# A change to a kernel

A Trainium2 kernel in raw Bass. Each change is traced through the code before it is run; then its result is given, and at the end why.

## The inputs

From the reference program:

~~~python
D_MODEL = 1024
BATCH = 1
SEQ = 256
DEPTH = 2
DEC_BATCH = 1
DEC_SEQ = 2048
PAST_LEN = 256
GRID_W = 64
HEAD_DIM = 64
N_GROUPS = 4
GROUP_W = D_MODEL // N_GROUPS
A_HEADS = GROUP_W // HEAD_DIM
A_KV = max(1, A_HEADS // 2)
B_HEADS = GROUP_W // HEAD_DIM
C_HEADS = GROUP_W // HEAD_DIM
D_HEADS = GROUP_W // HEAD_DIM
WINDOW = 128
QBLK = 128
NA_ROWS = 8
NA_COLS = 16
NA_QCOLS = 16
NA_KCOLS = 32
NCB = GRID_W // NA_QCOLS
CHUNK = 64
ROPE_BASE = 10000.0
EPS = 1e-6
NEG = -1e30
LB_FLOOR = 1e-30
IN_WIDTHS = (GROUP_W, A_KV * HEAD_DIM, A_KV * HEAD_DIM, GROUP_W,
             GROUP_W, GROUP_W, GROUP_W, GROUP_W,
             GROUP_W, GROUP_W, GROUP_W, GROUP_W,
             GROUP_W, GROUP_W, GROUP_W, GROUP_W, GROUP_W)
IN_WIDTH = sum(IN_WIDTHS)
kernel_name = 'hybrid_diffusion_parallel_heads_step'
_drawn_inputs = setup_inputs
def setup_inputs(seed: int = 0) -> dict:
    key = jax.random.key(seed)
    ks = jax.random.split(key, 20)
    nrm = jax.random.normal
    f32 = jnp.float32
    ret_init = jnp.log(2.0 ** (5.0 + jnp.arange(C_HEADS, dtype=f32)) - 1.0)
    return {
        'x_prompt': nrm(ks[0], (BATCH, SEQ, D_MODEL), f32),
        'x_sample': nrm(ks[1], (DEC_BATCH, DEC_SEQ, D_MODEL), f32),
        'c': nrm(ks[2], (DEC_BATCH, D_MODEL), f32),
        'cache_win_k': nrm(ks[3], (DEC_BATCH, DEPTH, PAST_LEN, A_KV, HEAD_DIM), f32),
        'cache_win_v': nrm(ks[4], (DEC_BATCH, DEPTH, PAST_LEN, A_KV, HEAD_DIM), f32),
        'cache_na_k': nrm(ks[5], (DEC_BATCH, DEPTH, PAST_LEN, B_HEADS, HEAD_DIM), f32),
        'cache_na_v': nrm(ks[6], (DEC_BATCH, DEPTH, PAST_LEN, B_HEADS, HEAD_DIM), f32),
        'state_ret': nrm(ks[7], (DEC_BATCH, DEPTH, 2, C_HEADS, HEAD_DIM, HEAD_DIM), f32),
        'state_hgrn': nrm(ks[8], (DEC_BATCH, DEPTH, 2, D_HEADS, HEAD_DIM, HEAD_DIM), f32),
        'c_ctx': nrm(ks[9], (D_MODEL,), f32),
        'w_ada': nrm(ks[10], (DEPTH, D_MODEL, 3 * D_MODEL), f32) * D_MODEL ** -0.5,
        'b_ada': nrm(ks[11], (DEPTH, 3 * D_MODEL), f32) * 0.02,
        'g_pre': 1.0 + 0.02 * nrm(ks[12], (DEPTH, D_MODEL), f32),
        'g_post': 1.0 + 0.02 * nrm(ks[13], (DEPTH, D_MODEL), f32),
        'w_in': nrm(ks[14], (DEPTH, D_MODEL, IN_WIDTH), f32) * D_MODEL ** -0.5,
        'w_out': nrm(ks[15], (DEPTH, D_MODEL, D_MODEL), f32) * D_MODEL ** -0.5,
        'attn_sink': nrm(ks[16], (DEPTH, A_HEADS), f32) * 0.5,
        'na_rpb': nrm(ks[17], (DEPTH, B_HEADS, 2 * NA_ROWS - 1, 2 * NA_COLS - 1), f32) * 0.1,
        'ret_decay_logit': ret_init[None, None, :] + 0.1 * nrm(ks[18], (DEPTH, 2, C_HEADS), f32),
        'hgrn_lb_logit': nrm(ks[19], (DEPTH, 2, D_HEADS * HEAD_DIM), f32) * 0.5,
    }
def setup_inputs(seed=0):
    import zlib
    import numpy as np
    out = dict(_drawn_inputs(seed))
    spreads = {}
    factors = {'state_hgrn': 8.0, 'g_post': 3.558, 'attn_sink': 8.0, 'na_rpb': 8.0}
    for name, (base, spread) in spreads.items():
        noise = np.random.default_rng([zlib.crc32(name.encode()), seed]).standard_normal(out[name].shape)
        drawn = base * np.exp(spread * noise) if base else spread * noise
        out[name] = __import__('jax').numpy.asarray(drawn.astype(out[name].dtype))
    for name, factor in factors.items():
        out[name] = (out[name] * factor).astype(out[name].dtype)
    return out
~~~

## The kernel

This version passes the check below. Parts that the changes do not touch are left out, as marked.

~~~python
from contextlib import ExitStack
import numpy as np
import concourse.bass as bass
from concourse import mybir
F32 = mybir.dt.float32
BF16 = mybir.dt.bfloat16
ALU = mybir.AluOpType
ACT = mybir.ActivationFunctionType
AX_X = mybir.AxisListType.X
P = 128
D_MODEL = 1024
KC = D_MODEL // P
DEPTH = 2
CTX, LAT, PAST = 256, 2048, 256
CT = CTX // P
NT = (CTX + LAT) // P
HD = 64
HEADS = 4
GW = HEADS * HD
IN_W = 4096
GRP = 512
NG = IN_W // GRP
ROW_W = IN_W + 2 * GW
NP = NT // 2
D_MAT, D_ROW, D_KEY, D_PAIR, D_W = 0, 4 * P, 8 * P, 8 * P + 8, 8 * P + 12
# ... lines 26 to 32 left out
LEVELS = 7
SLOTS = LEVELS - 1
# ... lines 35 to 38 left out
ROW_KIND = (0, 1, 1, 2)
COL_KIND = (0, 1, 1, 2)
KEY_COL = (0, 8, 24, 32)
# ... lines 42 to 44 left out
BAND_W = 15 * 32
BAND_N = 3 * 16 * HEADS * BAND_W
C_AQ, C_AK, C_AV, C_AG = 0, 256, 384, 512
# ... lines 48 to 53 stand in the diff
    before = t[:, None] < t[None, :]
    cols = {"ident": np.eye(P)}
    cols["window"] = np.where(np.abs(t[:, None] + P - np.arange(3 * P)[None, :]) <= WINDOW, 0.0, NEG)
    ahead = t[None, :] - t[:, None]
    cols["dist_f"] = np.maximum(ahead, 0)
    cols["dist_b"] = np.maximum(-ahead, 0)
    cols["keep_f"] = (ahead >= 0) * HD ** -0.5
    cols["keep_b"] = (ahead <= 0) * HD ** -0.5
    cols["row_f"] = np.broadcast_to(t[None, :] + 1.0, (P, P))
# ... lines 63 to 82 stand in the diff
    j, i = t % 64, np.arange(64)
    for lv in range(SLOTS):
        s = 2 ** lv
        same = (j[:, None] // (2 * s)) == (i[None, :] // (2 * s))
        keep[:, lv] = same & ((j[:, None] // s) % 2 != (i[None, :] // s) % 2)
# ... lines 88 to 90 left out
    at, parts = {}, []
# ... lines 92 to 94 left out
        at[name] = (n, n + a.shape[1])
# ... lines 96 to 103 left out
    for half, place in enumerate((pos // GRID_W, pos % GRID_W)):
# ... lines 105 to 113 left out
class Steps:
    def __init__(self, eng, sem, base):
        self.eng, self.sem, self.base, self.n = eng, sem, base, 0
    def mark(self, ins):
        ins.then_inc(self.sem, 1)
        self.n += 1
    def wait(self):
        self.eng.wait_ge(self.sem, self.base + self.n)
BAND_LOADS = DEPTH * (9 + 1 + 9)
class Own:
    def __init__(self, eng, sem):
        self.eng, self.sem, self.n = eng, sem, 0
    def mark(self, ins):
        ins.then_inc(self.sem, 1)
        self.n += 1
    def wait(self):
        self.eng.wait_ge(self.sem, self.n)
def need(eng, sem, value):
    if value > 0:
        eng.wait_ge(sem, value)
BACK = [CT - 1 - i for i in range(CT)] + [NT + CT - 1 - i for i in range(CT, NT)]
PROJ_ORDER = {
# ... lines 136 to 141 left out
SILU_COLS = {1: GW, 3: GW, 5: GRP, 6: GRP, 7: GW}
# ... lines 143 to 167 left out
PIECES = count_pieces()
# ... lines 169 to 198 left out
        self.turned = self.by_act = self.by_dve = self.weighed = 0
        self.k_in, self.q_in = [0] * 4, [0] * 2
        self.units = self.tiles = self.keys = 0
def count_attention(names, near_of, preps_of, k_inc, q_inc):
    made = {}
    n = Counts()
    for l in range(DEPTH):
        for name in names:
# ... lines 207 to 225 left out
            for slot in range(-2, 2 * NT + 1):
# ... lines 227 to 240 left out
                if slot >= 1:
                    tau = (slot - 1) // 2
                    for f, _ in enumerate(fills_of(p.near(tau) + CT)):
                        use(("t", slot - 1, f), f % 2 == 0)
                        n.weighed += 1
                        p.weighed[slot - 1, f] = n.weighed
            p.keys = list(p.key_at)
# ... lines 248 to 266 stand in the diff
    (x_all, cond_in, cwk, cwv, cnk, cnv, st_ret, st_hgrn, w_ada, b_ada, g_pre, g_post, w_in, w_out,
     sink_in, rpb_in, decay_in, lb_in, table_in, rope_in) = ins
    streams, out_wk, out_wv, out_nk, out_nv, out_ret, out_hgrn = outs
    rows = nc.dram_tensor("projected", (NT * P, ROW_W), F32, kind="Internal").ap()
    mixed = nc.dram_tensor("mixed", (NT * P, D_MODEL), F32, kind="Internal").ap()
    gate_row = nc.dram_tensor("gate_row", (2, D_MODEL), F32, kind="Internal").ap()
    decays = nc.dram_tensor("decays", (P, DEPTH, D_W), F32, kind="Internal").ap()
    bands = nc.dram_tensor("bands", (DEPTH * BAND_N,), F32, kind="Internal").ap()
# ... lines 275 to 277 left out
    def sb(stack, name, shape, dt=F32):
        return stack.enter_context(nc.sbuf_tensor(name, shape, dt))
    def sem(name):
        return arena.enter_context(nc.semaphore(name))
# ... lines 282 to 284 left out
        return bass.AP(tensor=dram.tensor, offset=(CTX + row * GRID_W + col) * width + at,
                       ap=[[GRID_W * width, n_rows], [width, n_cols], [1, n]])
    ident = sb(arena, "ident", [P, P])
# ... lines 288 to 295 left out
    stat = sb(arena, "stat", [P, 2, 8])
    ps = arena.enter_context(nc.psum_tensor("ps", [P, 8, GRP], F32))
    STAGES = 6
    (MODULATE, PROJECT, WIN, NEI, REST, HGRN) = range(STAGES)
# ... lines 300 to 308 left out
        a.out_t = sb(s, f"{name}_out_t", [P, 2, GW])
# ... lines 310 to 314 left out
    with ExitStack() as s:
# ... lines 316 to 355 left out
        with ExitStack() as s2:
# ... lines 357 to 381 left out
            hg.bed = sb(s2, "hg_bed", [P, 2, GW + 2])
            after = sb(s2, "after", [P, P])
# ... lines 384 to 413 stand in the diff
    lb_loaded = sem("lb_loaded")
    setup = sem("setup")
# ... lines 416 to 419 left out
    mod_ready = sem("mod_ready")
    gate_out = sem("gate_out")
# ... lines 422 to 428 stand in the diff
    proj_done = sem("proj_done")
    exp_ready = sem("exp_ready")
# ... lines 431 to 436 left out
    mx_in, xo_in = pair("mx_in"), pair("xo_in")
    y_done, yr_ready, y_ready, y_stored = sem("y_done"), sem("yr_ready"), sem("y_ready"), pair("y_stored")
    def gate(eng, l, stage):
        eng.drain().then_inc(stage_done, 1)
        eng.wait_ge(stage_done, (l * STAGES + stage + 1) * 5)
# ... lines 442 to 447 left out
    scored, nm_ready, e_ready, weighed, out_ready = (
        sem(x) for x in ("scored", "nm_ready", "e_ready", "weighed", "attention_ready"))
# ... lines 450 to 452 left out
    for a, name in ((ret, "ret"), (hg, "hg")):
        (a.bk_ready, a.bkv_done, a.bs_ready, a.kf_ready, a.kv_done, a.sf_ready, a.var_ready, a.r_ready, a.out_ready, a.n_step) = (
            sem(f"{name}_{x}") for x in ("bk_ready", "bkv_done", "bs_ready", "kf_ready", "kv_done", "sf_ready", "var_ready",
                                         "r_ready", "out_ready", "n_step"))
        a.s_in, a.s_saved, a.clear, a.tab_in, a.p_done, a.p_ready, a.o_done = (
            sem(f"{name}_{x}") for x in ("s_in", "s_saved", "clear", "tab_in", "p_done", "p_ready", "o_done"))
        a.b_in, a.raw_in, a.val_in = pair(f"{name}_b_in"), pair(f"{name}_raw_in"), pair(f"{name}_val_in")
    ret.stored, ret.gate_in = pair("ret_stored"), pair("ret_gate_in")
# ... lines 461 to 469 stand in the diff
    def piece_out(eng, p):
# ... lines 471 to 478 left out
    def load_w(sp, l, g):
        src = w_in[l].rearrange("(k p) n -> p k n", p=P)
        if g >= 2:
            sp.wait_ge(proj_done, W_USED[l, g - 2])
        if g < NG - 1:
            sp.dma_start(w_sb[:, g % 2], src[:, :, g * GRP:(g + 1) * GRP]).then_inc(w_loaded[g % 2], 16)
# ... lines 485 to 489 left out
    TURN_BANK, OUT_BANK = 6, 7
# ... lines 491 to 494 left out
    def tok(t):
        return bass.ds(t * P, P)
# ... lines 497 to 506 left out
    def _(sp):
        def cols(name, part=P):
            a, b = AT[name]
            return table_in[0:part, a:b]
# ... lines 511 to 522 left out
        for l in range(DEPTH):
# ... lines 524 to 671 left out
            def load_ret_gate(j):
                u, b = l * NT + j, j % 2
                if j >= 2:
                    sp.wait_ge(ret.out_ready, u - 1)
                sp.dma_start(ret.raw[:, b, 3 * GW:4 * GW], rows[tok(j), C_CG:C_CG + GW]).then_inc(ret.gate_in[b], 16)
            load_back_ret(0)
            load_back_ret(1)
            for m in range(BACK_SLOTS):
# ... lines 680 to 685 left out
                if 0 <= m - FORE + 1 < NT:
# ... lines 687 to 718 stand in the diff
                    if t >= 2:
                        sp.wait_ge(y_ready, l * NT + t - 1)
                    sp.dma_start(xo_t[:, t % 2], x_all[tok(t), :] if l == 0 else streams[l, tok(t), :]).then_inc(xo_in[t % 2], 16)
            gate(sp, l, HGRN)
    @block.gpsimd
    def _(pool):
# ... lines 725 to 728 left out
        pool.dma_start(decays, dec_new[:, :, :]).then_inc(dec_out, 16)
# ... lines 730 to 744 left out
        for l in range(DEPTH):
# ... lines 746 to 802 left out
            def rope_ret(j):
                u, b = l * NT + j, j % 2
                x, src, tab = ret.x[:, b], ret.raw[:, b, 0:2 * GW], ret.rope_t[:, b]
# ... lines 806 to 811 left out
                for s in range(2):
                    other = src.rearrange("p (h f s n) -> p h f s n", f=2, s=2, n=HD // 4)[:, :, :, 1 - s, :]
# ... lines 814 to 844 left out
            pool.wait_ge(ret.sf_ready, (l + 1) * NT)
# ... lines 846 to 850 left out
            pool.wait_ge(ret.s_saved, 64 * (l + 1))
            pool.wait_ge(hg.s_saved, 64 * l + 32)
# ... lines 853 to 865 stand in the diff
    @block.tensor
    def _(pe):
        pe.wait_ge(consts_in, 48)
        pe.wait_ge(setup, SETUP_DVE)
        for l in range(DEPTH):
            for n in range(KC):
                pe.wait_ge(wa_in[n % 2], 16 * (l * (KC // 2) + n // 2 + 1))
# ... lines 873 to 904 left out
            dense = project("first")
# ... lines 906 to 913 left out
            for a in (win, nei):
                plan = ATT[l, a.name]
                dense = project(a.name)
# ... lines 917 to 919 left out
                def prep(slot):
# ... lines 921 to 923 left out
                    for item in plan.preps[slot]:
                        if item[0] == "q":
# ... lines 926 to 930 left out
                            src, n = (a.q_rope if a is win else a.q_raw)[:, b], 2
                        else:
# ... lines 933 to 937 left out
                            src, n = (a.k_rope if a is win else a.k_raw)[:, k % 4], a.k_w // P
# ... lines 939 to 980 left out
                def turn(u, f):
                    use = plan.use["t", u, f]
                    if f == 0:
                        pe.wait_ge(e_ready, plan.unit + u + 1)
                    taken(pe, use.before)
                    for i, (hp, c) in enumerate(fills_of(plan.near(u // 2) + CT)[f]):
                        last = nc.tensor.transpose(ps[:, TURN_BANK, i * P:(i + 1) * P], a.e[:, u % 2, hp, c * P:(c + 1) * P], ident[:, :])
                    last.then_inc(turned_in, 1)
# ... lines 989 to 1042 left out
            def sums_to_end(table, lf, bank):
                nc.tensor.matmul(ps[:, bank, 0:GW], table[:, :], lf, start=True, stop=True)
                for g in range(2):
                    last = nc.tensor.matmul(ps[:, bank, GW + g:GW + g + 1], lf[:, g * P:(g + 1) * P], ones[:, :],
                                            start=True, stop=True)
                return last
# ... lines 1049 to 1072 left out
            def scores_ret(j):
# ... lines 1074 to 1078 left out
                for h in range(HEADS):
                    hp, g = h % 2, h // 2
                    rows_h = slice(hp * HD, (hp + 1) * HD)
# ... lines 1082 to 1084 left out
            def outputs_ret(j):
# ... lines 1086 to 1093 left out
                for h in range(HEADS):
                    hp, g = h % 2, h // 2
                    rows_h = slice(hp * HD, (hp + 1) * HD)
# ... lines 1097 to 1105 left out
            for m in range(BACK_SLOTS):
# ... lines 1107 to 1119 left out
                fill(2)
                if 0 <= j + 1 < NT:
# ... lines 1122 to 1167 stand in the diff
                    other = slice((1 - blk) * 64, (2 - blk) * 64)
# ... lines 1169 to 1178 stand in the diff
                hp, g = h % 2, h // 2
                rows_h = slice(hp * HD, (hp + 1) * HD)
                if h == 0:
                    need(pe, hg.gated, u)
                    pe.wait_ge(hg.kf_ready, u + 1)
                    pe.wait_ge(hg.val_in[b], 16 * (l * NP + t // 2 + 1))
                    need(pe, hg.sf_ready, u)
                    outer(hg.kd[:, b], hg.raw[:, b, 4 * GW:5 * GW], 1).then_inc(hg.kv_done, 1)
                else:
                    pe.wait_ge(hg.o_done, HEADS * u + h)
                pe.wait_ge(hg.p_ready, HEADS * u + h + 1)
# ... lines 1190 to 1205 stand in the diff
                            mm.then_inc(y_done, 1)
                        yield
# ... lines 1208 to 1233 stand in the diff
                        weigh(n - 1, h)
                        if h + 2 < HEADS:
                            weights(n - 1, h + 2)
                for _ in dense:
# ... lines 1238 to 1240 left out
    def _(act):
        nc.scalar.preload_act_table_set("natural_log_exp_and_others")
        act.wait_ge(consts_in, 48)
        nc.scalar.activation(cond_e[:, :, :], cond[:, :, :], ACT.Exp, scale=-1.0).then_inc(setup_act, 1)
        act.wait_ge(setup, SETUP_LB)
        nc.scalar.activation(lb_raw[:, :, :], lb_raw[:, :, :], ACT.Exp).then_inc(setup_act, 1)
# ... lines 1247 to 1270 left out
        own = Own(act, act_step)
        for l in range(DEPTH):
# ... lines 1273 to 1291 left out
            def take_piece(g, t):
# ... lines 1293 to 1296 left out
                bank, out = ps[:, p.bank, :], row_t[:, p.slot, :]
# ... lines 1298 to 1384 left out
            def norm_stats(a, t):
                u, st = l * NT + t, a.st[:, t % 2]
                steps = Steps(act, a.n_step, u)
# ... lines 1388 to 1397 left out
            def take_x(j):
                u, b = l * NT + j, j % 2
                act.wait_ge(ret.turned, u + 1)
                if j >= 2:
                    act.wait_ge(ret.p_done, u - 1)
                    act.wait_ge(ret.qd_ready, u - 1)
                nc.scalar.activation(ret.xT[:, b].rearrange("p k n -> p (k n)"), ps[:, 2, :], ACT.Copy).then_inc(ret.xT_ready, 1)
# ... lines 1405 to 1409 left out
            for m in range(BACK_SLOTS):
# ... lines 1411 to 1417 left out
                if 0 <= j + 1 < NT:
                    take_x(j + 1)
                if 0 <= j < NT:
                    square(j)
# ... lines 1422 to 1451 stand in the diff
                act.wait_ge(hg.tc_ready, HEADS * u + h + 1)
                need(act, hg.o_done, HEADS * u + h - 1)
                for blk in range(2):
                    at, other = slice(blk * 64, (blk + 1) * 64), slice((1 - blk) * 64, (2 - blk) * 64)
                    nc.scalar.activation(hg.p[at, h % 2, at], hg.tc[at, h % 2, :], ACT.Copy)
                    last = nc.scalar.activation(hg.p[at, h % 2, other], ps[at, 4 + h % 2, (SLOTS + 1) * 64:(SLOTS + 2) * 64],
                                                ACT.Copy)
                last.then_inc(hg.p_ready, 1)
            def y_rstd(t):
                u, b = l * NT + t, t % 2
# ... lines 1462 to 1490 stand in the diff
                if n >= 2:
                    y_rstd(n - 2)
            gate(act, l, HGRN)
    @block.vector
    def _(dve):
# ... lines 1496 to 1500 left out
        steps = Steps(dve, setup, 0)
        steps.mark(nc.vector.tensor_tensor(lbd[:, 0], lb_raw[:, 0], lb_raw[:, 1], ALU.max))
        steps.wait()
# ... lines 1504 to 1523 left out
        for d in range(DEPTH):
# ... lines 1525 to 1535 left out
            for hp in range(2):
                part = slice(hp * HD, (hp + 1) * HD)
                decay.mark(nc.vector.tensor_copy(lgp[part, :, :], lg[part, d].rearrange("p (a g h) -> p a g h", a=2, g=2)[:, :, :, hp]))
            dve.wait_ge(dec_act, at + 9)
            keys = dec_new[:, d, D_KEY:D_KEY + 2 * HEADS]
# ... lines 1541 to 1549 left out
        own = Own(dve, dve_step)
        for l in range(DEPTH):
# ... lines 1552 to 1856 left out
            gate(dve, l, REST)
# ... lines 1858 to 1886 stand in the diff
                need(dve, hg.tc_ready, HEADS * u + h)
                n = SLOTS + 1
                own.mark(nc.vector.tensor_tensor(hg.w[:, :, :].rearrange("p s n -> p (s n)"), ps[:, 4 + h % 2, 0:n * 64],
                                                 keep[:, :, :].rearrange("p s n -> p (s n)"), ALU.mult))
                own.wait()
                need(dve, hg.p_ready, HEADS * u + h - 1)
                nc.vector.tensor_reduce(hg.tc[:, h % 2, :], hg.w[:, :, :].rearrange("p s n -> p n s"), AX_X, ALU.add
                                        ).then_inc(hg.tc_ready, 1)
            def outputs_hg(t):
                b, u, c = t % 2, l * NT + t, 0 if t < CT else 1
                dve.wait_ge(hg.kv_done, u + 1)
                dve.wait_ge(hg.o_done, HEADS * (u + 1))
# ... lines 1899 to 1905 stand in the diff
                own.wait()
                own.mark(nc.vector.tensor_copy(hg.o_sq[:, :], o))
                dve.wait_ge(hg.val_in[b], 16 * (l * NP + t // 2 + 1))
                need(dve, hg.out_ready, u - 1)
                nc.vector.tensor_tensor(hg.o_c[:, b], o, hg.raw[:, b, 3 * GW:4 * GW], ALU.mult).then_inc(hg.gated, 1)
                own.wait()
                own.mark(nc.vector.tensor_tensor(hg.o_sq[:, :], hg.o_sq[:, :], hg.o_sq[:, :], ALU.mult))
                own.wait()
                nc.vector.reduce_sum(hg.st[:, b, 1], heads_of(hg.o_sq[:, :]), AX_X).then_inc(hg.var_ready, 1)
            def scaled_hg(t):
                b, u = t % 2, l * NT + t
# ... lines 1917 to 1960 stand in the diff
DEC_ACT, DEC_DVE = DEPTH * 17, DEPTH * 19
def kernel(**inputs):
# ... lines 1963 to 1988 left out
    outs = [nc.dram_tensor(f"out_{k}", s, F32, kind="ExternalOutput").ap() for k, s in shapes.items()]
# ... lines 1990 to 1996 left out
~~~

## The check

Each version is built for the chip and then run in the instruction-level simulator with its race detector on. The run must end, and the outputs must be finite and agree with the reference within bounds. A version can fail by a data race, a semaphore race, a deadlock, NaN or inf, wrong values, a read of memory that it has not written, or a refusal by the build. The simulator fills memory that was never written with NaN and refuses most reads of bytes that still belong to an earlier tile.

## Change 1, to the kernel above

~~~diff
--- before.py
+++ after.py
@@ -48,6 +48,7 @@
 C_BQ, C_BK, C_BV, C_BG = 768, 1024, 1280, 1536
 C_CQ, C_CK, C_CV, C_CG = 1792, 2048, 2304, 2560
 C_DQ, C_LF, C_DG, C_DI, C_KD = 2816, 3072, 3584, 3840, 4096
+TO_END, FROM_START, BEYOND, AHEAD = range(4)
 def shape_constants():
     t = np.arange(P)
     low = (t[:, None] >= 0)
@@ -63,20 +64,6 @@
     cols["row_b"] = np.broadcast_to(P - t[None, :], (P, P))
     cols["col_f"] = (P - 1.0 - t)[:, None]
     cols["col_b"] = (t * 1.0)[:, None]
-    sums_f, sums_b = np.zeros((P, 8, P)), np.zeros((P, 8, P))
-    for lv in range(LEVELS):
-        s = 2 ** lv
-        for i in range(P):
-            m = i // (2 * s) * 2 * s + s
-            if i >= m:
-                sums_f[m:i + 1, lv, i] = 1
-                sums_b[m:i, lv, i] = 1
-            else:
-                sums_f[i + 1:m, lv, i] = 1
-                sums_b[i:m, lv, i] = 1
-    sums_f[:, 7] = t[:, None] <= t[None, :]
-    sums_b[:, 7] = t[:, None] >= t[None, :]
-    cols["sums_f"], cols["sums_b"] = sums_f.reshape(P, -1), sums_b.reshape(P, -1)
     cols["after"] = (t[:, None] > t[None, :])
     cols["before"] = before
     keep = np.zeros((P, SLOTS + 1, 64))
@@ -248,19 +235,19 @@
             n.keys += len(p.keys)
             p.uses_end = previous
     return made
+TURN_BANKS = (0, 2, 3)
 def count_turns():
     turns = {}
     for l in range(DEPTH):
         for n in range(NT + 2):
             if n < NT:
-                turns[l, "x", n, 0] = len(turns)
-                turns[l, "x", n, 1] = len(turns)
+                for part in ("x", "decays", "keys"):
+                    turns[l, part, n] = len(turns)
             if n >= 2:
-                turns[l, "m", n - 2, 0] = len(turns)
-                turns[l, "m", n - 2, 1] = len(turns)
+                turns[l, "mixed", n - 2] = len(turns)
+                turns[l, "own", n - 2] = len(turns)
     return turns
 TURNS = count_turns()
-SUMS = 9
 ATT = count_attention(("win", "nei"), {"win": win_near, "nei": nei_near}, {"win": win_preps, "nei": nei_preps},
                       {"win": 48, "nei": 16}, {"win": 32, "nei": 16})
 def build(nc, ins, outs):
@@ -384,30 +371,29 @@
             hg.sb = sb(s2, "hg_sb", [P, 2, P])
             hg.sb_all = sb(s2, "hg_sb_all", [P, NT, P])
     with ExitStack() as s:
+        hg.raw = sb(s, "hg_raw", [P, 2, 7 * GW])
+        wo_sb = sb(s, "wo_sb", [P, KC, D_MODEL])
+        gp_sb = sb(s, "gp_sb", [P, 2, D_MODEL])
         hg.sf = sb(s, "hg_sf", [P, 2, P])
-        hg.raw = sb(s, "hg_raw", [P, 2, 7 * GW])
+        keep = sb(s, "keep", [P, SLOTS + 1, 64])
+        past = sb(s, "past", [P, P])
+        mx_t = sb(s, "mx_t", [P, 2, 3 * GW])
+        xo_t = sb(s, "xo_t", [P, 2, D_MODEL])
         hg.kd = sb(s, "hg_kd", [P, 2, GW])
         hg.out_t = sb(s, "hg_out_t", [P, 2, GW])
         hg.o_c = sb(s, "hg_o_c", [P, 2, GW])
         hg.o_sq = sb(s, "hg_o_sq", [P, GW])
         hg.st = sb(s, "hg_st", [P, 2, 4, HEADS])
-        hg.ed = sb(s, "hg_ed", [P, 2, GW + 2])
+        hg.ed = sb(s, "hg_ed", [P, 2, GW])
         hg.xT = sb(s, "hg_xT", [P, 2, 6, P])
-        hg.d = sb(s, "hg_d", [P, 2, 2, 8, P])
-        hg.q = sb(s, "hg_q", [P, 2, 2, LEVELS, P])
-        hg.k = sb(s, "hg_k", [P, 2, 2, LEVELS, P])
+        hg.d = sb(s, "hg_d", [P, 2, 4, 2 * P])
+        hg.q = sb(s, "hg_q", [P, 2, LEVELS, 2, P])
+        hg.k = sb(s, "hg_k", [P, 2, LEVELS, 2, P])
         hg.qx = sb(s, "hg_qx", [P, 2, 2, 2, P])
         hg.ks = sb(s, "hg_ks", [P, 2, 2, P])
         hg.w = sb(s, "hg_w", [P, SLOTS + 1, 64])
         hg.tc = sb(s, "hg_tc", [P, 2, 64])
         hg.p = sb(s, "hg_p", [P, 2, P])
-        sums = sb(s, "sums", [P, 2, 8, P])
-        keep = sb(s, "keep", [P, SLOTS + 1, 64])
-        past = sb(s, "past", [P, P])
-        wo_sb = sb(s, "wo_sb", [P, KC, D_MODEL])
-        gp_sb = sb(s, "gp_sb", [P, 2, D_MODEL])
-        mx_t = sb(s, "mx_t", [P, 2, 3 * GW])
-        xo_t = sb(s, "xo_t", [P, 2, D_MODEL])
         mT = sb(s, "mT", [P, 2, KC, P])
         y_t = sb(s, "y_t", [P, 2, D_MODEL])
     consts_in = sem("consts_in")
@@ -422,7 +408,7 @@
     w_loaded = pair("w_loaded")
     x_in, x_normed = pair("x_in"), sem("x_normed")
     act_step, dve_step = sem("act_step"), sem("dve_step")
-    yr_step, y_step = sem("yr_step"), sem("y_step")
+    yr_step = sem("yr_step")
     rstd_ready = sem("rstd_ready")
     x_turned = sem("x_turned")
     h_act, h_dve = sem("h_act"), sem("h_dve")
@@ -461,9 +447,11 @@
     ret.x_ready, ret.x_step, ret.turned, ret.xT_ready, ret.qd_ready, ret.centred, ret.squared, ret.scaled = (
         sem(f"ret_{x}") for x in ("x_ready", "x_step", "turned", "xT_ready", "qd_ready", "centred", "squared", "scaled"))
     hg.summed, hg.decayed = sem("hg_summed"), sem("hg_decayed")
-    hg.gated, hg.qk_ready, hg.tc_ready = sem("hg_gated"), sem("hg_qk_ready"), sem("hg_tc_ready")
+    hg.gated, hg.qk_ready, hg.qx_ready, hg.tc_ready, hg.ones_ready = (
+        sem(f"hg_{x}") for x in ("gated", "qk_ready", "qx_ready", "tc_ready", "ones_ready"))
     dec_in, dec_dve, dec_act, dec_out = (sem(x) for x in ("dec_in", "dec_dve", "dec_act", "dec_out"))
-    bank_turned, bank_taken, sums_done, sums_taken = (sem(x) for x in ("bank_turned", "bank_taken", "sums_done", "sums_taken"))
+    bank_turned, bank_taken = sem("bank_turned"), sem("bank_taken")
+    y_scaled = sem("y_scaled")
     def taken(eng, use):
         if use is not None:
             eng.wait_ge(taken_act if use.by_act else taken_dve, use.taken)
@@ -687,32 +675,36 @@
                     load_ret_values(m - FORE + 1)
                 if 0 <= m - FORE - 1 < NT:
                     load_ret_gate(m - FORE - 1)
-            gate(sp, l, REST)
-            for k, name in enumerate(("sums_f", "sums_b")):
-                sp.dma_start(sums[:, k].rearrange("p s n -> p (s n)"), cols(name)).then_inc(hg.tab_in, 16)
+            def load_hg(n):
+                u, b = l * NT + n, n % 2
+                if n >= 2:
+                    sp.wait_ge(bank_turned, TURNS[l, "keys", n - 2] + 1)
+                    sp.wait_ge(hg.kf_ready, u - 1)
+                sp.dma_start(hg.raw[:, b, 0:3 * GW], rows[tok(n), C_DQ:C_DG]).then_inc(hg.raw_in[b], 16)
+                sp.dma_start(hg.raw[:, b, 5 * GW:7 * GW], rows[tok(n), C_KD:C_KD + 2 * GW]).then_inc(hg.raw_in[b], 16)
+                if n >= 2:
+                    sp.wait_ge(hg.gated, u - 1)
+                    sp.wait_ge(hg.o_done, HEADS * (u - 1))
+                sp.dma_start(hg.raw[:, b, 3 * GW:5 * GW], rows[tok(n), C_DG:C_DG + 2 * GW]).then_inc(hg.val_in[b], 16)
+            last = PIECES[(l,) + PROJ_ORDER["rest"][-1]]
+            sp.wait_ge(proj_done, last.n + 1)
+            sp.dma_start(past[:, :], cols("after")).then_inc(hg.tab_in, 16)
+            load_hg(0)
             sp.dma_start(keep[:, :, :].rearrange("p s n -> p (s n)"), cols("keep")).then_inc(hg.tab_in, 16)
-            sp.dma_start(past[:, :], cols("after")).then_inc(hg.tab_in, 16)
+            load_hg(1)
             for g, src in enumerate(state_ap(st_hgrn, l, 0)):
                 sp.dma_start(hg.sf[:, 1, g * HD:(g + 1) * HD], src).then_inc(hg.s_in, 16)
             sp.dma_start(wo_sb[:, :, :], w_out[l].rearrange("(k p) n -> p k n", p=P)).then_inc(wo_in, 16)
             for c in range(2):
                 sp.dma_start(gp_sb[:, c], gate_row[c:c + 1, :].broadcast_to([P, D_MODEL])).then_inc(wo_in, 16)
+            gate(sp, l, REST)
             for n in range(NT + 2):
-                u, b = l * NT + n, n % 2
-                if n < NT:
-                    if n >= 2:
-                        sp.wait_ge(sums_done, SUMS * (u - 1))
-                        sp.wait_ge(hg.kf_ready, u - 1)
-                    sp.dma_start(hg.raw[:, b, 0:3 * GW], rows[tok(n), C_DQ:C_DG]).then_inc(hg.raw_in[b], 16)
-                    sp.dma_start(hg.raw[:, b, 5 * GW:7 * GW], rows[tok(n), C_KD:C_KD + 2 * GW]).then_inc(hg.raw_in[b], 16)
-                    if n >= 2:
-                        sp.wait_ge(hg.gated, u - 1)
-                        sp.wait_ge(hg.o_done, HEADS * (u - 1))
-                    sp.dma_start(hg.raw[:, b, 3 * GW:5 * GW], rows[tok(n), C_DG:C_DG + 2 * GW]).then_inc(hg.val_in[b], 16)
+                if 2 <= n < NT:
+                    load_hg(n)
                 t = n - 1
                 if 0 <= t < NT:
                     if t >= 2:
-                        sp.wait_ge(bank_turned, TURNS[l, "m", t - 2, 1] + 1)
+                        sp.wait_ge(bank_turned, TURNS[l, "own", t - 2] + 1)
                     sp.dma_start(mx_t[:, t % 2], mixed[tok(t), 0:3 * GW]).then_inc(mx_in[t % 2], 16)
                 t = n - 2
                 if 0 <= t < NT:
@@ -853,13 +845,29 @@
             for b in range(2):
                 pool.wait_ge(ret.stored[b], 16 * NP * (l + 1))
             gate(pool, l, REST)
-            for t in range(NT):
-                if t == CT:
+            def clear_decays(t):
+                u, b = l * NT + t, t % 2
+                if t >= 2:
+                    pool.wait_ge(hg.qk_ready, u - 1)
+                nc.gpsimd.memset(hg.d[:, b, BEYOND:AHEAD + 1], 1.0).then_inc(hg.ones_ready, 1)
+            def add_residual(t):
+                u, b = l * NT + t, t % 2
+                pool.wait_ge(y_scaled, u + 1)
+                pool.wait_ge(xo_in[b], 16 * (l * NP + t // 2 + 1))
+                nc.gpsimd.tensor_tensor(y_t[:, b], y_t[:, b], xo_t[:, b], ALU.add).then_inc(y_ready, 1)
+                pool.wait_ge(y_ready, u + 1)
+                pool.dma_start(streams[l + 1, tok(t), :], y_t[:, b]).then_inc(y_stored[b], 16)
+            clear_decays(0)
+            clear_decays(1)
+            for n in range(NT + 3):
+                if n == CT:
                     pool.wait_ge(hg.sf_ready, l * NT + CT)
                     save_states(hg, hg.sf, out_hgrn, 0)
-                    pool.wait_ge(hg.s_saved, 64 * (l + 1))
-                pool.wait_ge(y_ready, l * NT + t + 1)
-                pool.dma_start(streams[l + 1, tok(t), :], y_t[:, t % 2]).then_inc(y_stored[t % 2], 16)
+                if n >= 3:
+                    add_residual(n - 3)
+                if 1 <= n < NT - 1:
+                    clear_decays(n + 1)
+            pool.wait_ge(hg.s_saved, 64 * (l + 1))
             for b in range(2):
                 pool.wait_ge(y_stored[b], 16 * (l + 1) * NP)
             gate(pool, l, HGRN)
@@ -1122,46 +1130,37 @@
                     scores_ret(j + 1)
                 fill(2)
             gate(pe, l, REST)
-            pe.wait_ge(hg.tab_in, 64 * (l + 1))
-            def turn(key, blocks):
+            pe.wait_ge(hg.tab_in, 32 * (l + 1))
+            def turn(key, blocks, at=0):
                 n = TURNS[(l,) + key]
-                need(pe, bank_taken, n)
+                bank = TURN_BANKS[n % 3]
+                need(pe, bank_taken, n - 2)
+                if at:
+                    nc.tensor.matmul(ps[:, bank, 0:at], past[:, :], hg.raw[:, key[1] % 2, GW:2 * GW], start=True, stop=True)
                 for k, src in enumerate(blocks):
-                    last = nc.tensor.transpose(ps[:, 0, k * P:(k + 1) * P], src, ident[:, :])
+                    last = nc.tensor.transpose(ps[:, bank, at + k * P:at + (k + 1) * P], src, ident[:, :])
                 last.then_inc(bank_turned, 1)
-            def turn_hg(t, part):
+            def turn_hg(t):
+                x = hg.raw[:, t % 2]
+                pe.wait_ge(hg.raw_in[t % 2], 32 * (l * NP + t // 2 + 1))
+                turn(("decays", t), [x[:, 2 * GW:2 * GW + P], x[:, 2 * GW + P:3 * GW], x[:, GW:GW + P], x[:, GW + P:2 * GW]])
+                turn(("x", t), [x[:, 0:P], x[:, P:GW], x[:, 5 * GW:5 * GW + P], x[:, 5 * GW + P:6 * GW]])
+                turn(("keys", t), [x[:, 6 * GW:6 * GW + P], x[:, 6 * GW + P:7 * GW]], GW)
+            def turn_mixed(t):
                 b = t % 2
-                if part == 0:
-                    pe.wait_ge(hg.raw_in[b], 32 * (l * NP + t // 2 + 1))
-                blocks = ((0, P, 5 * GW, 5 * GW + P), (6 * GW, 6 * GW + P))[part]
-                turn(("x", t, part), [hg.raw[:, b, at:at + P] for at in blocks])
-            def turn_mixed(t, part):
+                pe.wait_ge(mx_in[b], 16 * (l * NP + t // 2 + 1))
+                turn(("mixed", t), [mx_t[:, b, k * P:(k + 1) * P] for k in range(4)])
+            def turn_own(t):
                 b = t % 2
-                if part == 0:
-                    pe.wait_ge(mx_in[b], 16 * (l * NP + t // 2 + 1))
-                    turn(("m", t, 0), [mx_t[:, b, k * P:(k + 1) * P] for k in range(4)])
-                else:
-                    pe.wait_ge(hg.out_ready, l * NT + t + 1)
-                    turn(("m", t, 1), [mx_t[:, b, k * P:(k + 1) * P] for k in (4, 5)]
-                         + [hg.out_t[:, b, k * P:(k + 1) * P] for k in (0, 1)])
-            def sums_of(t, n):
-                b, f = t % 2, SUMS * (l * NT + t) + n
-                need(pe, sums_taken, f - 1)
-                if n == 0:
-                    last = sums_to_end(past, hg.raw[:, b, GW:2 * GW], 2 + f % 2)
-                else:
-                    d, g, half = (n - 1) // 4, (n - 1) // 2 % 2, (n - 1) % 2
-                    at = GW * (1 + d) + g * P
-                    last = nc.tensor.matmul(ps[:, 2 + f % 2, :], hg.raw[:, b, at:at + P],
-                                            sums[:, d, 4 * half:4 * half + 4, :].rearrange("p s n -> p (s n)"),
-                                            start=True, stop=True)
-                last.then_inc(sums_done, 1)
+                pe.wait_ge(hg.out_ready, l * NT + t + 1)
+                turn(("own", t), [mx_t[:, b, k * P:(k + 1) * P] for k in (4, 5)] + [hg.out_t[:, b, k * P:(k + 1) * P] for k in (0, 1)])
             def weights(t, h):
                 b, u = t % 2, l * NT + t
                 hp, g = h % 2, h // 2
                 rows_h = slice(hp * HD, (hp + 1) * HD)
                 if h == 0:
                     pe.wait_ge(hg.qk_ready, u + 1)
+                    pe.wait_ge(hg.qx_ready, u + 1)
                 need(pe, hg.p_ready, HEADS * u + h - 1)
                 for blk in range(2):
                     at = slice(blk * 64, (blk + 1) * 64)
@@ -1169,10 +1168,10 @@
                     def slot(n):
                         return ps[at, 4 + hp, n * 64:(n + 1) * 64]
                     for lv in range(SLOTS):
-                        nc.tensor.matmul(slot(lv), hg.k[rows_h, b, g, lv, at], hg.q[rows_h, b, g, lv, at], start=True, stop=True)
+                        nc.tensor.matmul(slot(lv), hg.k[rows_h, b, lv, g, at], hg.q[rows_h, b, lv, g, at], start=True, stop=True)
                     nc.tensor.matmul(slot(SLOTS), hg.ks[rows_h, b, g, at], hg.xT[rows_h, b, g, at], start=True, stop=True)
-                    last = nc.tensor.matmul(slot(SLOTS + 1), hg.k[rows_h, b, g, LEVELS - 1, at],
-                                            hg.q[rows_h, b, g, LEVELS - 1, other], start=True, stop=True)
+                    last = nc.tensor.matmul(slot(SLOTS + 1), hg.k[rows_h, b, LEVELS - 1, g, at],
+                                            hg.q[rows_h, b, LEVELS - 1, g, other], start=True, stop=True)
                 last.then_inc(hg.p_done, 1)
             def weigh(t, h):
                 b, u, c = t % 2, l * NT + t, 0 if t < CT else 1
@@ -1190,16 +1189,18 @@
                 out = ps[:, 1, h * HD:(h + 1) * HD]
                 nc.tensor.matmul(out, hg.p[:, h % 2, :], hg.raw[:, b, 4 * GW + h * HD:4 * GW + (h + 1) * HD],
                                  start=True, stop=False)
-                nc.tensor.matmul(out, hg.qx[rows_h, b, g, 0, :], hg.sf[rows_h, c, g * HD:(g + 1) * HD],
+                nc.tensor.matmul(out, hg.qx[rows_h, b, FROM_START, g, :], hg.sf[rows_h, c, g * HD:(g + 1) * HD],
                                  start=False, stop=False)
-                nc.tensor.matmul(out, hg.qx[rows_h, b, g, 1, :], hg.sb_all[rows_h, t, g * HD:(g + 1) * HD],
+                nc.tensor.matmul(out, hg.qx[rows_h, b, TO_END, g, :], hg.sb_all[rows_h, t, g * HD:(g + 1) * HD],
                                  start=False, stop=True).then_inc(hg.o_done, 1)
             def project_out(t):
                 u = l * NT + t
-                pe.wait_ge(bank_taken, TURNS[l, "m", t, 1] + 1)
-                need(pe, y_step, u)
+                pe.wait_ge(bank_taken, TURNS[l, "mixed", t] + 1)
+                need(pe, y_scaled, u)
                 for g in range(2):
                     for k in range(KC):
+                        if g == 0 and k == 4:
+                            pe.wait_ge(bank_taken, TURNS[l, "own", t] + 1)
                         mm = nc.tensor.matmul(ps[:, 6 + g, :], mT[:, t % 2, k, :], wo_sb[:, k, g * GRP:(g + 1) * GRP],
                                               start=(k == 0), stop=(k == KC - 1))
                         if g == 1 and k == KC - 1:
@@ -1208,26 +1209,16 @@
             pe.wait_ge(wo_in, 48 * (l + 1))
             for n in range(NT + 2):
                 if n < NT:
-                    turn_hg(n, 0)
-                    sums_of(n, 0)
-                    sums_of(n, 1)
-                    turn_hg(n, 1)
-                    sums_of(n, 2)
-                    sums_of(n, 3)
+                    turn_hg(n)
+                dense = project_out(n - 2) if n >= 2 else iter(())
                 if n >= 2:
-                    turn_mixed(n - 2, 0)
-                if n < NT:
-                    sums_of(n, 4)
-                    sums_of(n, 5)
-                if n >= 2:
-                    turn_mixed(n - 2, 1)
-                if n < NT:
-                    for k in range(6, SUMS):
-                        sums_of(n, k)
-                dense = project_out(n - 2) if n >= 2 else iter(())
+                    turn_mixed(n - 2)
                 if 1 <= n <= NT:
                     weights(n - 1, 0)
                     weights(n - 1, 1)
+                if n >= 2:
+                    turn_own(n - 2)
+                if 1 <= n <= NT:
                     for h in range(HEADS):
                         for _ in range(4):
                             next(dense, None)
@@ -1422,30 +1413,30 @@
                 if 1 <= m < 2 * NT + 1 and pieces[m - 1][0] == 6:
                     bounds_ln(*pieces[m - 1])
             gate(act, l, REST)
-            def take_hg(t, part):
-                b, u, n = t % 2, l * NT + t, TURNS[l, "x", t, part]
+            def turned(key):
+                n = TURNS[(l,) + key]
                 act.wait_ge(bank_turned, n + 1)
+                return ps[:, TURN_BANKS[n % 3], :]
+            def take_x(t):
+                b, u = t % 2, l * NT + t
                 need(act, hg.p_done, HEADS * (u - 1))
                 need(act, hg.qk_ready, u - 1)
-                k = 4 - 2 * part
-                nc.scalar.activation(hg.xT[:, b, 4 * part:4 * part + k].rearrange("p k n -> p (k n)"), ps[:, 0, 0:k * P], ACT.Copy
-                                     ).then_inc(bank_taken, 1)
-            def take_sums(t, n):
+                nc.scalar.activation(hg.xT[:, b, 0:4].rearrange("p k n -> p (k n)"), turned(("x", t)), ACT.Copy).then_inc(bank_taken, 1)
+            def take_decays(t):
                 b, u = t % 2, l * NT + t
-                f = SUMS * u + n
-                act.wait_ge(sums_done, f + 1)
-                if n == 0:
-                    need(act, hg.sf_ready, u - 1)
-                    out, src = hg.ed[:, b], ps[:, 2 + f % 2, 0:GW + 2]
-                else:
-                    need(act, hg.qk_ready, u)
-                    d, g, half = (n - 1) // 4, (n - 1) // 2 % 2, (n - 1) % 2
-                    out, src = hg.d[:, d, g, 4 * half:4 * half + 4].rearrange("p s n -> p (s n)"), ps[:, 2 + f % 2, :]
-                nc.scalar.activation(out, src, ACT.Exp).then_inc(sums_taken, 1)
-            def take_mixed(t, part):
-                act.wait_ge(bank_turned, TURNS[l, "m", t, part] + 1)
+                need(act, hg.qk_ready, u - 1)
+                need(act, hg.sf_ready, u - 1)
+                nc.scalar.activation(hg.d[:, b, 0:2].rearrange("p a n -> p (a n)"), turned(("decays", t)), ACT.Exp).then_inc(bank_taken, 1)
+            def take_keys(t):
+                b, u = t % 2, l * NT + t
+                bank = turned(("keys", t))
+                need(act, hg.kf_ready, u - 1)
+                nc.scalar.activation(hg.ed[:, b], bank[:, 0:GW], ACT.Exp)
+                nc.scalar.activation(hg.xT[:, b, 4:6].rearrange("p k n -> p (k n)"), bank[:, GW:2 * GW], ACT.Copy).then_inc(bank_taken, 1)
+            def take_mixed(t, name, at):
+                bank = turned((name, t))
                 need(act, y_done, l * NT + t - 1)
-                nc.scalar.activation(mT[:, t % 2, 4 * part:4 * part + 4, :], ps[:, 0, :].rearrange("p (k n) -> p k n", n=P), ACT.Copy
+                nc.scalar.activation(mT[:, t % 2, at:at + 4, :], bank.rearrange("p (k n) -> p k n", n=P), ACT.Copy
                                      ).then_inc(bank_taken, 1)
             def weights_out(t, h):
                 u = l * NT + t
@@ -1462,29 +1453,17 @@
                 steps = Steps(act, yr_step, u * 2)
                 act.wait_ge(y_done, u + 1)
                 need(act, y_stored[b], 16 * (l * NP + t // 2))
-                need(act, y_step, u - 1)
+                need(act, y_scaled, u - 1)
                 rstd(ps[:, 6:8, :], b, steps, yr_ready, y_t[:, b].rearrange("p (k n) -> p k n", n=GRP))
             for n in range(NT + 2):
                 if n < NT:
-                    take_hg(n, 0)
-                    take_sums(n, 0)
-                    take_sums(n, 1)
+                    take_decays(n)
+                    take_x(n)
+                    take_keys(n)
                 if n >= 2:
+                    take_mixed(n - 2, "mixed", 0)
                     norm_stats(hg, n - 2)
-                if n < NT:
-                    take_hg(n, 1)
-                    take_sums(n, 2)
-                    take_sums(n, 3)
-                if n >= 2:
-                    take_mixed(n - 2, 0)
-                if n < NT:
-                    take_sums(n, 4)
-                    take_sums(n, 5)
-                if n >= 2:
-                    take_mixed(n - 2, 1)
-                if n < NT:
-                    for k in range(6, SUMS):
-                        take_sums(n, k)
+                    take_mixed(n - 2, "own", 4)
                 if 1 <= n <= NT:
                     for h in range(HEADS):
                         weights_out(n - 1, h)
@@ -1858,29 +1837,52 @@
             nc.vector.memset(hg.sf[:, 0, :], 0.0).then_inc(hg.clear, 1)
             dve.wait_ge(hg.clear, l + 1)
             dve.wait_ge(hg.s_in, 32 * (l + 1))
-            dve.wait_ge(hg.tab_in, 64 * (l + 1))
+            dve.wait_ge(hg.tab_in, 32 * (l + 1))
             def keys_hg(t):
                 b, u = t % 2, l * NT + t
                 dve.wait_ge(hg.raw_in[b], 32 * (l * NP + t // 2 + 1))
-                dve.wait_ge(sums_taken, SUMS * u + 1)
+                dve.wait_ge(bank_taken, TURNS[l, "keys", t] + 1)
                 need(dve, hg.kv_done, u - 1)
                 nc.vector.tensor_tensor(hg.kd[:, b], hg.ed[:, b, 0:GW], hg.raw[:, b, 5 * GW:6 * GW], ALU.mult
                                         ).then_inc(hg.kf_ready, 1)
-                dve.wait_ge(bank_taken, TURNS[l, "x", t, 1] + 1)
                 need(dve, hg.o_done, HEADS * (u - 1))
                 nc.vector.tensor_tensor(hg.ks[:, b], hg.xT[:, b, 2:4], hg.xT[:, b, 4:6], ALU.add)
-            def levels_hg(t, d, levels):
-                b, u, x, decays = t % 2, l * NT + t, hg.xT[:, t % 2], hg.d[:, d]
-                if levels[0] == 0:
-                    dve.wait_ge(sums_taken, SUMS * u + 1 + 4 * (d + 1))
-                    nc.vector.tensor_tensor(hg.qx[:, b, :, d], decays[:, :, LEVELS], x[:, 0:2], ALU.mult)
-                for lv in levels:
-                    for out, src, half in ((hg.q, x[:, 0:2], 1 - d), (hg.k, x[:, 2 + 2 * d:4 + 2 * d], d)):
-                        def part(y):
-                            return y.rearrange("p g (m f s) -> p g m f s", f=2, s=2 ** lv)[:, :, :, half, :]
-                        last = nc.vector.tensor_tensor(part(out[:, b, :, lv]), part(decays[:, :, lv]), part(src), ALU.mult)
-                if d == 1 and levels[-1] == LEVELS - 1:
+            def level_hg(t, lv):
+                u, b, s = l * NT + t, t % 2, 2 ** lv
+                m, size = 2 * P // (2 * s), 2 * P
+                q, k, x, d = hg.q[:, b, lv], hg.k[:, b, lv], hg.xT[:, b], hg.d[:, b]
+                def halves(y, step=s, at=0):
+                    return bass.AP(tensor=y.tensor, offset=y.offset + at, ap=[list(y.ap[0]), [2 * s, m], [step, 2], [1, s]])
+                def half(place, upper):
+                    y = d[:, place]
+                    return bass.AP(tensor=y.tensor, offset=y.offset + upper * s, ap=[list(y.ap[0]), [2 * s, m], [1, s]])
+                def whole(place, at):
+                    y = d[:, place]
+                    return bass.AP(tensor=y.tensor, offset=y.offset + at, ap=[list(y.ap[0]), [2 * s, m], [0, s]])
+                if lv == 0:
+                    dve.wait_ge(bank_taken, TURNS[l, "keys", t] + 1)
+                    dve.wait_ge(hg.ones_ready, u + 1)
+                own.wait()
+                own.mark(nc.vector.tensor_tensor(halves(q), halves(d, size + s, TO_END * size), halves(x), ALU.mult))
+                last = nc.vector.tensor_tensor(halves(k), halves(d, size + s, BEYOND * size), halves(x, size + s, size), ALU.mult)
+                if lv < LEVELS - 1:
+                    own.mark(last)
+                    own.wait()
+                    own.mark(nc.vector.tensor_tensor(half(BEYOND, 0), half(BEYOND, 0), whole(FROM_START, 2 * s - 1), ALU.mult))
+                    own.mark(nc.vector.tensor_tensor(half(AHEAD, 1), half(AHEAD, 1), whole(TO_END, 0), ALU.mult))
+                else:
                     last.then_inc(hg.qk_ready, 1)
+                def both(start, step, inner):
+                    return bass.AP(tensor=d.tensor, offset=d.offset + start, ap=[list(d.ap[0]), [step, 2], [2 * s, m], [inner, s]])
+                x_end = both(0, size + s, 1)
+                own.wait()
+                own.mark(nc.vector.tensor_tensor(x_end, x_end, both(s, size - 1, 0), ALU.mult))
+            def edges_hg(t):
+                b = t % 2
+                own.wait()
+                nc.vector.tensor_tensor(hg.qx[:, b].rearrange("p a g n -> p a (g n)"), hg.d[:, b, 0:2],
+                                        hg.xT[:, b, 0:2].rearrange("p g n -> p (g n)").unsqueeze(1).broadcast_to([P, 2, 2 * P]), ALU.mult
+                                        ).then_inc(hg.qx_ready, 1)
             def masked_hg(t, h):
                 u = l * NT + t
                 dve.wait_ge(hg.p_done, HEADS * u + h + 1)
@@ -1899,7 +1901,7 @@
                 need(dve, hg.sf_ready, u)
                 for g in range(2):
                     at = slice(g * HD, (g + 1) * HD)
-                    last = nc.vector.scalar_tensor_tensor(hg.sf[:, c, at], hg.sf[:, c, at], hg.ed[:, b, GW + g:GW + g + 1],
+                    last = nc.vector.scalar_tensor_tensor(hg.sf[:, c, at], hg.sf[:, c, at], hg.d[:, b, FROM_START, (g + 1) * P - 1:(g + 1) * P],
                                                           ps[:, 1, KV_AT + g * HD:KV_AT + (g + 1) * HD], ALU.mult, ALU.add)
                 last.then_inc(hg.sf_ready, 1)
                 o = ps[:, 1, 0:GW]
@@ -1917,44 +1919,44 @@
                 dve.wait_ge(hg.r_ready, u + 1)
                 dve.wait_ge(hg.gated, u + 1)
                 if t >= 2:
-                    dve.wait_ge(bank_turned, TURNS[l, "m", t - 2, 1] + 1)
+                    dve.wait_ge(bank_turned, TURNS[l, "own", t - 2] + 1)
                 nc.vector.tensor_tensor(heads_of(hg.out_t[:, b]), heads_of(hg.o_c[:, b]),
                                         hg.st[:, b, 3].unsqueeze(2).broadcast_to([P, HEADS, HD]), ALU.mult
                                         ).then_inc(hg.out_ready, 1)
-            def residual(t):
+            def scaled_y(t):
                 u, b, c = l * NT + t, t % 2, 0 if t < CT else 1
-                steps = Steps(dve, y_step, u)
-                y = y_t[:, b].rearrange("p (k n) -> p k n", n=GRP)
                 dve.wait_ge(yr_ready, u + 1)
-                dve.wait_ge(xo_in[b], 16 * (l * NP + t // 2 + 1))
-                steps.mark(nc.vector.scalar_tensor_tensor(
-                    y, ps[:, 6:8, :], stat[:, b, 2:3], gp_sb[:, c].rearrange("p (k n) -> p k n", n=GRP),
-                    ALU.mult, ALU.mult))
-                steps.wait()
-                nc.vector.tensor_tensor(y_t[:, b], y_t[:, b], xo_t[:, b], ALU.add).then_inc(y_ready, 1)
+                nc.vector.scalar_tensor_tensor(
+                    y_t[:, b].rearrange("p (k n) -> p k n", n=GRP), ps[:, 6:8, :], stat[:, b, 2:3],
+                    gp_sb[:, c].rearrange("p (k n) -> p k n", n=GRP), ALU.mult, ALU.mult).then_inc(y_scaled, 1)
             dve.wait_ge(wo_in, 48 * (l + 1))
             for n in range(NT + 2):
+                if n >= 2:
+                    scaled_hg(n - 2)
                 if n >= 3:
-                    residual(n - 3)
+                    scaled_y(n - 3)
                 if n < NT:
                     keys_hg(n)
-                if n >= 2:
-                    scaled_hg(n - 2)
-                if n < NT:
-                    levels_hg(n, 0, range(LEVELS))
+                    level_hg(n, 0)
                 if 1 <= n <= NT:
                     masked_hg(n - 1, 0)
                     masked_hg(n - 1, 1)
                 if n < NT:
-                    levels_hg(n, 1, range(0, 4))
+                    for lv in range(1, 4):
+                        level_hg(n, lv)
                 if 1 <= n <= NT:
                     masked_hg(n - 1, 2)
                 if n < NT:
-                    levels_hg(n, 1, range(4, LEVELS))
+                    for lv in range(4, 6):
+                        level_hg(n, lv)
                 if 1 <= n <= NT:
                     masked_hg(n - 1, 3)
+                if n < NT:
+                    level_hg(n, 6)
+                    edges_hg(n)
+                if 1 <= n <= NT:
                     outputs_hg(n - 1)
-            residual(NT - 1)
+            scaled_y(NT - 1)
             gate(dve, l, HGRN)
     arena.close()
 SETUP_LB, SETUP_DVE = 3, 12
~~~

### Trace

1. Hunks in order.
   - Constants: the place indices TO_END..AHEAD are added and the sums tables removed.
   - `count_turns`: keys x, decays, keys, mixed, own, with `TURN_BANKS = (0, 2, 3)`.
   - SBUF: the last stack is reordered, `hg.d` becomes [P,2,4,256], `hg.q`/`hg.k` get a new dim order, and `sums` is gone.
   - Semaphores: `qx_ready`, `ones_ready` and `y_scaled` are added; `sums_done`, `sums_taken` and `y_step` are removed.
   - SP: `load_hg` with early loads before `gate(sp, l, REST)`.
   - Pool: `clear_decays`, `add_residual`.
   - PE: `turn` over three banks, `turn_hg`, `turn_mixed`, `turn_own`.
   - ACT: `take_decays`, `take_x`, `take_keys`, `take_mixed`.
   - DVE: `level_hg`, `edges_hg`, `scaled_y`.

2. SBUF space. `sums` frees 8192 B, and `hg.d` goes from 16384 to 8192 B per partition. The stack shrinks by about 16 KiB. `hg.sb_all` sits in a closed stack and is still read by `weigh`; the shrinkage moves the new end down, away from it.

3. Early loads. `hg.raw` (14336 B), `wo_sb` (32768), `gp_sb` (8192), `hg.sf` (1024), `keep` (1792) and `past` (512) come first, 58624 B in all. SP waits `proj_done >= last.n + 1` before filling them. What lay under those bytes is in the omitted lines 316 to 355, and the row-store waits are omitted too, so nothing is decided from them. `tab_in` gets two DMAs of 16 per layer, and both waiters ask 32*(l+1), which is consistent.

4. `load_hg(n)` for n >= 2. Does it overwrite raw too early? It waits `bank_turned` past keys of n-2. The PE's keys turn is the last of the three PE readers of columns 0:3GW and 6GW:7GW, and MATMULs complete in program order. `kf_ready >= u-1` covers the DVE read of 5GW:6GW. `gated` and `o_done` cover 3GW:5GW. This closes.

5. Level arithmetic at s=1. `halves(d, size + s, TO_END*size)` picks TO_END in the lower half and FROM_START in the upper. The keys take BEYOND lower and AHEAD upper, with x offsets 256 and 256+256+s. That agrees with the old tables: lf_b gives lower queries, lf_f upper. BEYOND lower is multiplied by FROM_START at 2s-1 before `x_end` alters it, with `own.wait()` between. The last FROM_START element of each 128-token group is the full product, which `outputs_hg` now uses.

6. Reuse of `hg.d`. `edges_hg` reads `hg.d` after `qk_ready` has been raised. Can ACT overwrite it for tile t+2? `take_decays` also needs `sf_ready >= u-1`, raised by `outputs_hg`, which follows `edges_hg` on DVE and itself reads `hg.d`. Pool clears only BEYOND and AHEAD, whose last readers raise `qk_ready`. For `xT`, `take_x` needs `p_done`, and PE's `weights` waits `qx_ready` first. All of these are held.

7. Turn numbers. Layer 0: n=0 gives x=0, decays=1, keys=2. n=1 gives x=3, decays=4, keys=5. n=2 gives x=6, decays=7, keys=8, mixed=9, own=10. n=3 starts at x=11. PE however issues `turn(("decays", t)...)` first, then `turn(("x", t)...)`, then keys. ACT also runs `take_decays`, `take_x`, `take_keys`. Counts and indices therefore differ within the first pair.

8. Does that swap deadlock? At n=0, PE turns decays (bank 2, count 1), then x (bank 0, count 2). `take_decays` waits `bank_turned >= 2`, which arrives since x needs only `bank_taken >= -2`. `take_x` waits 1. `take_keys` waits 3. At n=2, decays (index 7) needs taken >= 5, x needs 4 and keys (8) needs 6, none of which depends on a take from tile 2. No cycle appears.

9. Is each bank free when rewritten? At n=1: decays 4 uses bank 2, earlier decays 1, and needs taken >= 2. The first two takes are decays and x, so both banks 2 and 0 are free. x 3 goes to bank 0 after that. Keys 5 in bank 3 needs taken >= 3, meaning keys 2 was taken. At n=1 all is sound.

10. At n=2 the takes so far total 6. Decays 7 goes to bank `TURN_BANKS[1]` = 2 and needs 5; x 6 to bank 0 needs 4; keys 8 to bank 3 needs 6. Then `turn_mixed(0)` has n=9, bank `TURN_BANKS[0]` = 0, and `need(pe, bank_taken, 7)`. The previous occupant of bank 0 is x 6, just turned for tile 2.

11. What makes `bank_taken` 7? ACT runs `take_decays(2)` first, and its `.then_inc(bank_taken, 1)` raises 6 to 7. Only the next instruction, `take_x(2)`, reads bank 0 and raises it to 8. So PE's wait for 7 is met by the decays take while bank 0 is still unread or being read. The transposes of `mx_t` blocks 0 to 3 write all 512 columns of bank 0.

12. Could another line order that write after `take_x(2)`? Before the mixed transposes PE waits only on `mx_in[b]`, SP's load of `mixed`. `dense = project_out(n - 2)` is a generator not yet advanced, so its waits are not issued. `weights(1, 0)` and its waits come after `turn_mixed`. ACT's own waits in `take_x` (`bank_turned >= 7`, `p_done`, `qk_ready`) hold ACT back, not PE. Nothing orders the read before the write. The Trainium skill's PSUM page says a TensorE write and a ScalarE access to one bank and quadrant at once are a collision, so the overlap is a fault even apart from the bytes.

13. Repetition: for base k at a step n >= 2, mixed is k+3 in x's bank and waits k+1, the count after decays alone. The same hole appears for every n from 2 to NT-1 in both layers. Own (k+4) reuses decays' bank and needs k+2, by when both are taken. The next step's decays (k+6) shares the bank of mixed k+3 and needs k+4, which covers it.

14. Remaining places. Pool's add uses SBUF operands only and waits `y_scaled` and `xo_in`. `scaled_y` precedes the store through `y_ready`. ACT's next write to `y_t` waits `y_stored`. PE's bank 6/7 rewrite waits `y_scaled`. `level_hg` overwrites q/k after `keys_hg` waited `o_done >= HEADS*(u-1)`. These hold.

15. Weighing. The fault is the swapped order of decays and x against `TURNS`: PE's mixed transposes in bank 0 at n=2 are unordered with ACT's `take_x(2)`. No wait closes it on any schedule, so the race detector should meet it in the first layer. Wrong `xT` values would follow only later. The forecast is a data race on PSUM.

Verdict before the run: it fails with a data race (chance of passing: 4 in 100).

### Result

The version failed with a data race.

~~~text
PsumBankConflict: PSUM bank conflict (core 0): PE WRITE(ps) and the earlier Activation READ(ps) both use PSUM bank 0, partitions 0-31, and nothing orders them: the earlier instruction is Activation instruction #898 and engine PE is only synchronized with Activation instructions through #897.
Prior Instruction I-21980 : ACT Activation wait:S[bank_turned]>=7 out=[dt.float32@hg_xT_set:[[1536, 128], [1, 512]]] in=[dt.float32@ps_set:[[4096, 128], [1, 512]], 0, 1, 0] func=ActivationFunctionType.Copy  update:S[bank_taken]++1
Current Instruction I-9469 :  PE Matmult wait:S[bank_taken]>=7 out=[dt.float32@ps_set:[[4096, 128], [1, 128]]] in=[dt.float32@ident_set:[[128, 128], [1, 128]], dt.float32@mx_t_set:[[1536, 128], [1, 128]]] start_tensor_calc=True stop_tensor_calc=True is_transpose=True tile_size=(128, 128) tile_position=(0, 0) 
~~~

## Trying a fix

Steps 11 and 12 found this: PE's matmult waits `bank_taken` for 7, while Activation #898, the `hg_xT` copy from bank 0, is beyond #897. `count_turns` must number decays before x, as both engines run them; one line there corrects every dependent wait and bank.

~~~diff
--- before.py
+++ after.py
@@ -242,5 +242,5 @@
         for n in range(NT + 2):
             if n < NT:
-                for part in ("x", "decays", "keys"):
+                for part in ("decays", "x", "keys"):
                     turns[l, part, n] = len(turns)
             if n >= 2:
~~~

With turn numbers, PE order and ACT order equal, turn n waits for n-2 takes, exactly through the last user of its bank. At n=2, mixed 9 shares bank 0 with decays 6, and 7 takes cover it; own 10 and x 7 share bank 2. Keys keep their numbers and no wait becomes circular. Remaining risk lies in the early loads and the omitted code beneath them, which this fault may not have exposed fully. Chance of passing: 82 in 100.

The patched version passed the check.

The run confirms that the renumbering removes the race and exposes no second fault in the simulator; the patched version was not run on a chip. It cures the fault: the new wait values match the turn and take order. No overlap or part of the change is given up. Another place to mend is the call order, swapping decays and x both in `turn_hg` and in the ACT loop; that variant was not run.

## Why change 1 failed

The rule comes from the code: in `need(pe, bank_taken, n - 2)`, a count of n-2 proves that index n-3 was taken only if that take is among the first n-2, as it always is when takes follow index order. Before the change, one bank and `need(pe, bank_taken, n)` asked for all earlier takes, whatever their order.

A chip is exposed too. The transposes can overwrite bank 0 before `take_x` has read it, and overlapping accesses raise `PSUM_COLLISION` with wrong data, by the Trainium skill's PSUM page. How often they overlap there is not run.

The trace in hindsight. The forecast before the run of change 1 was right. Steps 7, 10 and 11 decided it, and they hold: index 9 in bank 0 and a wait for 7 that the decays take meets. Step 13 holds as well.

Step 2's placement of `hg.sb_all` and step 3's bytes under the early loads rest on left-out lines. Step 3 left its question open; the patched version keeps those loads unchanged and passed, so the simulator found no fault there. The trace named no second fault.

To carry over. When several PSUM banks rotate by a computed index and one counter guards them, compare the numbering order with the order in which the producer turns and the consumer takes. Then check, for each reuse, which take actually brings the counter to the awaited value.
